# A change to a kernel

A Trainium2 kernel in raw Bass. Each change is traced through the code before it is run; then its result is given, and at the end why.

## The inputs

From the reference program:

~~~python
D_MODEL = 1024
BATCH = 1
SEQ = 512
DEPTH = 2
DEC_BATCH = 8
DEC_SEQ = 4
PAST_LEN = 4096
PAGE_SIZE = 128
ML_HEADS = 4
ML_DK = 64
ML_DV = 64
ML_W = ML_HEADS * ML_DV
GD_HEADS = 4
GD_DK = 128
GD_DV = 128
GD_KW = GD_HEADS * GD_DK
GD_VW = GD_HEADS * GD_DV
GD_CONV = 4
GD_CONV_CH = 2 * GD_KW + GD_VW
HG_HEADS = 4
HG_DK = 64
HG_DV = 64
HG_W = HG_HEADS * HG_DV
MIX_W = ML_W + GD_VW + HG_W
D_FF = -(-8 * D_MODEL // (3 * 256)) * 256
CHUNK = 64
EPS = 1e-6
NEG = -1e30
IN_SIZES = (ML_HEADS * ML_DK, ML_HEADS * ML_DK, ML_W, ML_W, ML_HEADS, ML_HEADS,
            GD_KW, GD_KW, GD_VW, GD_VW, GD_HEADS, GD_HEADS,
            HG_HEADS * HG_DK, HG_HEADS * HG_DK, HG_W, HG_W)
IN_WIDTH = sum(IN_SIZES)
kernel_name = 'hymba_style_mlstm_gdn_hgrn2_step'
_drawn_inputs = setup_inputs
def setup_inputs(seed: int = 0) -> dict:
    key = jax.random.key(seed)
    ks = jax.random.split(key, 24)
    f32 = jnp.float32
    def nrm(k, shape, scale):
        return jax.random.normal(k, shape, f32) * scale
    dt = jnp.exp(jax.random.uniform(ks[14], (DEPTH, GD_HEADS), f32, math.log(1e-3), math.log(0.1)))
    return {
        'x_prompt': nrm(ks[0], (BATCH, SEQ, D_MODEL), 1.0),
        'x_sample': nrm(ks[1], (DEC_BATCH, DEC_SEQ, D_MODEL), 1.0),
        'state_mlstm_C': nrm(ks[2], (DEPTH, DEC_BATCH, ML_HEADS, ML_DK, ML_DV), 0.1),
        'state_mlstm_n': jnp.abs(nrm(ks[3], (DEPTH, DEC_BATCH, ML_HEADS, ML_DK), 0.1)),
        'state_mlstm_m': nrm(ks[4], (DEPTH, DEC_BATCH, ML_HEADS), 0.5),
        'state_gdn_S': nrm(ks[5], (DEPTH, DEC_BATCH, GD_HEADS, GD_DK, GD_DV), 0.1),
        'state_gdn_conv': nrm(ks[6], (DEPTH, DEC_BATCH, GD_CONV - 1, GD_CONV_CH), 1.0),
        'state_hgrn_S': nrm(ks[7], (DEPTH, DEC_BATCH, HG_HEADS, HG_DK, HG_DV), 0.3),
        'norm1_w': 1.0 + nrm(ks[8], (DEPTH, D_MODEL), 0.02),
        'w_in': nrm(ks[9], (DEPTH, D_MODEL, IN_WIDTH), D_MODEL ** -0.5),
        'ml_i_bias': nrm(ks[10], (DEPTH, ML_HEADS), 0.1),
        'ml_f_bias': 3.0 + 3.0 * jax.random.uniform(ks[11], (DEPTH, ML_HEADS), f32),
        'ml_norm_w': 1.0 + nrm(ks[12], (DEPTH, ML_DV), 0.02),
        'gd_conv_w': nrm(ks[13], (DEPTH, GD_CONV, GD_CONV_CH), GD_CONV ** -0.5),
        'gd_A_log': jnp.log(jax.random.uniform(ks[15], (DEPTH, GD_HEADS), f32, 1.0, 16.0)),
        'gd_dt_bias': dt + jnp.log(-jnp.expm1(-dt)),
        'gd_norm_w': 1.0 + nrm(ks[16], (DEPTH, GD_DV), 0.02),
        'hg_lower_bounds': nrm(ks[17], (DEPTH, HG_HEADS * HG_DK), 0.1),
        'hg_norm_w': 1.0 + nrm(ks[18], (DEPTH, HG_DV), 0.02),
        'w_out': nrm(ks[19], (DEPTH, MIX_W, D_MODEL), MIX_W ** -0.5),
        'norm2_w': 1.0 + nrm(ks[20], (DEPTH, D_MODEL), 0.02),
        'w_gate_up': nrm(ks[21], (DEPTH, D_MODEL, 2 * D_FF), D_MODEL ** -0.5),
        'w_down': nrm(ks[22], (DEPTH, D_FF, D_MODEL), D_FF ** -0.5),
        'final_norm_w': 1.0 + nrm(ks[23], (D_MODEL,), 0.02),
    }
def setup_inputs(seed=0):
    import zlib
    import numpy as np
    out = dict(_drawn_inputs(seed))
    spreads = {}
    factors = {'ml_norm_w': 13.414,
     'gd_norm_w': 12.957,
     'hg_norm_w': 7.52,
     'norm2_w': 2.942,
     'final_norm_w': 8.462}
    for name, (base, spread) in spreads.items():
        noise = np.random.default_rng([zlib.crc32(name.encode()), seed]).standard_normal(out[name].shape)
        drawn = base * np.exp(spread * noise) if base else spread * noise
        out[name] = __import__('jax').numpy.asarray(drawn.astype(out[name].dtype))
    for name, factor in factors.items():
        out[name] = (out[name] * factor).astype(out[name].dtype)
    return out
~~~

## The kernel

This version passes the check below. Parts that the changes do not touch are left out, as marked.

~~~python
from contextlib import ExitStack, contextmanager
import numpy as np
import concourse.bass as bass
from concourse import mybir
F32 = mybir.dt.float32
F32R = mybir.dt.float32r
U32 = mybir.dt.uint32
ALU = mybir.AluOpType
ACT = mybir.ActivationFunctionType
AX = mybir.AxisListType
P = 128
D, SEQ, DEPTH, NSEQ, DSEQ = 1024, 512, 2, 8, 4
SAMP = NSEQ * DSEQ
TOK = SEQ + SAMP
HALF = TOK // 2
NT = SEQ // P + 1
H = 4
DKM, DKG, DKH = 64, 128, 64
CONV = 4
GT = 3 * H * DKG // P
KT = D // P
FF = 2816
FT = FF // P
MIX = H * (DKM + DKG + DKH)
EPS = 1e-6
# ... lines 26 to 28 left out
ML_QK, ML_VO, GD_QKV, GD_G, HG_QF, HG_IG = 0, 512, 1032, 2568, 3088, 3600
GROUP = 520
# ... lines 31 to 33 left out
LI, LF, GG, BETA = 0, 4, 8, 12
# ... lines 35 to 38 left out
def constants():
    s, t = np.meshgrid(np.arange(P), np.arange(P), indexing="ij")
    parts, at, n = [], {}, 0
    def put(name, a):
        nonlocal n
        at[name] = (n, a.shape[1])
# ... lines 45 to 71 left out
    sig = Signals(nc)
# ... lines 73 to 79 left out
def tile_rows(i):
    return SAMP if i == NT - 1 else P
class Memory:
    def __init__(self, nc, stack, const_at, n_const):
# ... lines 84 to 88 left out
        self.top = 0
        self.bank = [stack.enter_context(nc.psum_tensor(f"bank{i}", [P, 512], F32)) for i in range(8)]
# ... lines 91 to 93 left out
        self.hT_at = self.top
        self.hT = self.take(KT, TOK)
# ... lines 96 to 100 left out
        self.gdS = self.take(GT, NSEQ, CONV - 1 + DSEQ)
# ... lines 102 to 105 left out
        self.tokp = self.take(NT, 3, GROUP)
        self.act = self.view(work, FT, TOK)
        self.top, tokp_end = work + FT * TOK, self.top
        self.down_slab = self.take(SLOTS, 512)
        self.sq_sum, self.sq_spare = (self.view(self.top + i * TOK, TOK) for i in range(2))
        self.silu = self.take(4, HALF)
        self.rstd2 = self.take(TOK)
# ... lines 113 to 119 stand in the diff
        self.final_w = self.take(KT)
        self.mcol = self.take(4)
        self.mcol_s = self.take(4)
        self.S_gd = self.take(H, 1, DKG)
        self.m_ml = self.take(H, 1)
        assert self.top <= self.arena
# ... lines 126 to 131 left out
    def open_area(self):
        with self.tensor([ARENA], F32) as t:
            self.area = t
            at = self.words - 4 * (DKM + 1 + DKH)
# ... lines 136 to 147 left out
    def take(self, *shape):
        ap = self.view(self.top, *shape)
        self.top += int(np.prod(shape))
        assert self.top <= self.words
        return ap
    def c(self, name, rows=P):
        at, n = self.const_at[name]
        return self.const[0:rows, at:at + n]
def layer_rows(m):
# ... lines 157 to 166 stand in the diff
    with phase(nc) as (sig, block):
        @block.sync
        def _(sp):
            sp.dma_start(m.const, d["consts"]).then_inc(sig["const_loaded"], 16)
            for i in range(NT):
                src = d["x_prompt"][0, i * P:(i + 1) * P, :] if i < NT - 1 else \
                    d["x_sample"].rearrange("b t n -> (b t) n")
                sp.dma_start(xt[0:tile_rows(i), i, :], src).then_inc(sig[f"x{i}_loaded"], 16)
            sp.dma_start(lbr[0:2 * DEPTH, :],
# ... lines 176 to 181 stand in the diff
        @block.tensor
        def _(pe):
            pe.wait_ge(sig["const_loaded"], 16)
            pe.wait_ge(sig["bounds_loaded"], 16)
            pe.transpose(m.bank[0][:, 0:2 * DEPTH], lbr[0:2 * DEPTH, :], m.c("ident", 2 * DEPTH)[:, 0:2 * DEPTH]
                         ).then_inc(sig["bounds_turned"], 1)
            for i in range(NT):
                n = tile_rows(i)
                pe.wait_ge(sig[f"x{i}_loaded"], 16)
                for g in range(2):
# ... lines 192 to 194 left out
                    for k in range(4):
                        kt = 4 * g + k
                        mm = pe.transpose(m.bank[1 + u % 6][:, k * n:(k + 1) * n], xt[0:n, i, kt * P:(kt + 1) * P],
                                          m.c("ident", n)[:, 0:n])
# ... lines 199 to 204 stand in the diff
            dve.wait_ge(sig["bounds_turned"], 1)
            dve.tensor_copy(pr, b).then_inc(sig["bounds"], 1)
            dve.wait_ge(sig["bounds"], 1)
            dve.tensor_tensor(mx, pr[:, 0:2], pr[:, 2:4], ALU.max).then_inc(sig["bounds"], 1)
            dve.wait_ge(sig["bounds"], 2)
            for l in range(DEPTH):
# ... lines 211 to 225 left out
            for i in range(NT):
# ... lines 227 to 229 left out
                for step, left in enumerate((4, 2, 1)):
                    if step > 0:
                        dve.wait_ge(sig["halved"], 2 * i + step)
                    out = m.sq_sum[:, i * P:i * P + n].unsqueeze(1) if left == 1 else x[:, 0:left, 0:n]
# ... lines 234 to 240 stand in the diff
            act.wait_ge(sig["bounds_shifted"], DEPTH)
            act.activation(pr, m.lb, ACT.Exp).then_inc(sig["bounds_exp"], 1)
            for i in range(NT):
                n = tile_rows(i)
# ... lines 245 to 254 left out
def three_passes(pe, out, wH, wL, hH, hL, first, last):
    pe.matmul(out, wH, hH, start=first, stop=False)
    pe.matmul(out, wH, hL, start=False, stop=False)
    return pe.matmul(out, wL, hH, start=False, stop=last)
def rows_of(w, one, k, cols):
    return w[one, k * P:(k + 1) * P, cols].rearrange("o p n -> (o p) n")
class Slabs:
    def __init__(self, sig, raw, high, low):
        self.sig, self.raw, self.highs, self.lows = sig, raw, high, low
        self.slots = raw.shape[1]
    def all_free(self, pe):
        for s in range(self.slots):
            pe.sem_inc(self.sig[f"slot{s}_used"], 1)
    def all_split(self, dve):
        for s in range(self.slots):
            dve.sem_inc(self.sig[f"slot{s}_split"], 1)
    def load(self, sp, s, n, src, width=512):
        sp.wait_ge(self.sig[f"slot{s}_split"], n + 1)
        dst = self.raw[:, s, 0:width]
        if len(src.shape) == 3:
            dst = dst.rearrange("p (g n) -> p g n", g=src.shape[1])
        sp.dma_start(dst, src).then_inc(self.sig[f"slot{s}_loaded"], 16)
    def high(self, act, s, n, width=512, freed=None):
        act.wait_ge(self.sig[f"slot{s}_loaded"], 16 * n + 16)
        act.wait_ge(*(freed or (self.sig[f"slot{s}_used"], n + 1)))
        act.copy(self.highs[:, s, 0:width], self.raw[:, s, 0:width]).then_inc(self.sig[f"slot{s}_high"], 1)
    def low(self, dve, s, n, width=512):
        dve.wait_ge(self.sig[f"slot{s}_high"], n + 1)
        dve.tensor_tensor(self.lows[:, s, 0:width], self.raw[:, s, 0:width],
                          self.highs[:, s, 0:width].bitcast(F32), ALU.subtract
                          ).then_inc(self.sig[f"slot{s}_split"], 1)
    def wait(self, pe, s, n):
        pe.wait_ge(self.sig[f"slot{s}_split"], n + 2)
    def used(self, s):
        return self.sig[f"slot{s}_used"]
HALF_OF = (slice(0, HALF), slice(HALF, TOK))
def norm_square(act, m, sig, k, sq):
    act.activation(sq, m.x[:, k], ACT.Square).then_inc(sig["squares"], 1)
def norm_sum(dve, m, sig, k, sq):
    if k < KT:
# ... lines 295 to 297 left out
        total, more = sq[k % 2], sq[k]
    else:
        dve.wait_ge(sig["square_sum"], KT - 2)
        total, more = sq[0], sq[1]
    dve.tensor_tensor(total, total, more, ALU.add).then_inc(sig["square_sum"], 1)
def norm_total(pe, m, sig, total):
    for half in range(2):
        pe.matmul(m.bank[half][:, 0:HALF], m.c("ones"), total[:, HALF_OF[half]], start=True, stop=True
                  ).then_inc(sig["total"], 1)
def norm_rstd(act, m, sig, rstd):
    for half in range(2):
        act.wait_ge(sig["total"], half + 1)
        act.activation(rstd[:, HALF_OF[half]], m.bank[half][:, 0:HALF], ACT.Ln, scale=1.0 / D, bias=EPS
                       ).then_inc(sig["rstd_ln"], 1)
    act.wait_ge(sig["rstd_ln"], 2)
    act.activation(rstd, rstd, ACT.Exp, scale=-0.5).then_inc(sig["rstd"], 1)
class Moving:
    def __init__(self, sig, made, high, low):
        self.sig, self.made, self.highs, self.lows = sig, made, high, low
    def high(self, act, k, wait=True):
        if wait:
            act.wait_ge(self.sig["h_made"], k + 1)
        act.copy(self.highs[:, k], self.made[:, k]).then_inc(self.sig["h_high"], 1)
    def low(self, dve, k, base=0):
        dve.wait_ge(self.sig["h_high"], base + k + 1)
        dve.tensor_tensor(self.lows[:, k], self.made[:, k], self.highs[:, k].bitcast(F32), ALU.subtract
                          ).then_inc(self.sig["h_split"], 1)
def norm_apply(dve, m, sig, h, w, rstd, behind, base=0):
    dve.wait_ge(sig["rstd"], 1)
    for k in range(KT + 1):
        if k < KT:
            dve.scalar_tensor_tensor(out=h.made[:, k], in0=m.x[:, k], scalar=w[:, k:k + 1], in1=rstd,
                                     op0=ALU.mult, op1=ALU.mult).then_inc(sig["h_made"], 1)
        if k > 0:
            h.low(dve, k - 1, base)
            behind(k - 1)
def feature_group(pe, m, sig, slabs, h, n, g, h_base=None, begin=0):
    for k in range(begin, KT):
        slabs.wait(pe, k, n)
        if h_base is not None:
            pe.wait_ge(sig["h_split"], h_base + k + 1)
        for b in range(8):
            t, half = b // 2, b % 2
            if k == 0:
                pe.wait_ge(sig["first_banks_read" if b < 4 else "last_banks_read"], 4 * g + b % 4 + 1)
            tile = slice(t * P, (t + 1) * P)
            mm = three_passes(pe, m.bank[b][:, 0:HALF], slabs.highs[:, k, tile], slabs.lows[:, k, tile],
                              h.highs[:, k, HALF_OF[half]], h.lows[:, k, HALF_OF[half]], k == 0, k == KT - 1)
            if k == KT - 1:
                mm.then_inc(sig["bank_done"], 1)
            elif b == 7:
# ... lines 349 to 373 stand in the diff
    END = NT - 1
    units, flat_units = [], [(n, p) for n in range(len(FLAT)) for p in range(NT)]
    while flat_units:
        at = len(units)
        units.append(("norm", at // 4 - 1) if at in (4, 8, 12, 16) else ("flat", flat_units.pop(0)))
    norm_sq = [m.view(bufs_at + i * SEQ, SEQ) for i in range(2)]
    low_part = m.view(bufs_at + 2 * SEQ, GROUP)
# ... lines 381 to 384 left out
    with parts, phase(nc) as (sig, block):
        def tensor(shape, dtype):
            return parts.enter_context(m.tensor(shape, dtype))
        slabs = Slabs(sig, tensor([KT, GROUP], F32), tensor([KT, GROUP], F32R), tensor([KT, GROUP], F32R))
        h = Moving(sig, made, tensor([KT, TOK], F32R), tensor([KT, TOK], F32R))
# ... lines 390 to 406 stand in the diff
            for key, name, n in (("ibias", "ml_i_bias", 4), ("fbias", "ml_f_bias", 4), ("negA", "gd_A_log", 4),
                                 ("dtb", "gd_dt_bias", 4), ("mlw", "ml_norm_w", 64), ("hgw", "hg_norm_w", 64),
                                 ("gdw", "gd_norm_w", 128)):
                sp.dma_start(rows[key], bc(d[name][one, :], P, n)).then_inc(sig["small_loaded"], 16)
            for n, c0 in enumerate((ML_QK, HG_QF) + tuple(c0 for _, c0, _ in FLAT)):
                for k in range(KT):
# ... lines 413 to 431 stand in the diff
                feature_group(pe, m, sig, slabs, h, g, g)
            for u, (kind, what) in enumerate(units, FIRST):
                pe.wait_ge(sig["first_banks_read" if u % 4 < 2 else "last_banks_read"],
                           2 * (u // 4 * 2 + u % 2) + 2)
                if kind == "norm":
                    for half in range(2):
                        pe.wait_ge(sig["norm_squares"], 2 * what + half + 1)
                        pe.matmul(m.bank[2 * (u % 4) + half][:, :], m.c("ones"), norm_sq[half], start=True, stop=True
                                  ).then_inc(sig["bank_done"], 1)
# ... lines 441 to 443 left out
                w2 = FLAT[n][2] // 2
                n_tok, tokens = tile_rows(i), slice(i * P, i * P + tile_rows(i))
                for k in range(KT):
                    if p == 0:
                        slabs.wait(pe, k, NF + n)
                    for half in range(2):
                        cols = slice(half * w2, (half + 1) * w2)
# ... lines 451 to 461 left out
                        if k == KT - 1:
                            mm.then_inc(sig["bank_done"], 1)
                        elif p == END and half == 1:
                            mm.then_inc(slabs.used(k), 1)
        def evacuate(eng, copy, mine):
# ... lines 467 to 478 stand in the diff
            def plain(g, to):
                features(g, lambda t: to[:, t, 0:SEQ], lambda t: to[:, t, SEQ:])
            def sample_unit(u, place, w2):
# ... lines 482 to 504 stand in the diff
                    return
                if (u % 4) // 2 != mine:
                    return
# ... lines 508 to 515 stand in the diff
            mine_behind = 1 - mine
            def step(g, evac):
                for k in range(6):
                    split(k, g + 1)
# ... lines 520 to 531 left out
            def deltanet():
# ... lines 533 to 535 left out
            def others():
# ... lines 537 to 539 left out
                for u, (kind, what) in enumerate(units, FIRST):
# ... lines 541 to 544 left out
                    place, _, width = FLAT[n]
# ... lines 546 to 556 left out
        def _(act):
            def convolve(t):
# ... lines 559 to 561 left out
            def norm(u, a):
# ... lines 563 to 570 left out
            def activations(n, p):
                if (n, p) == (0, 2):
                    act.wait_ge(sig["first_banks_read"], 4 + 4 * NF)
                    act.wait_ge(sig["last_banks_read"], 4 + 4 * NF)
                    act.activation(m.hgF[:, 0:2, :], m.hgF[:, 0:2, :], ACT.Silu)
                    act.activation(m.hgF[:, 2:4, :], m.hgF[:, 2:4, :], ACT.Sigmoid)
                elif p == 1 and n > 0:
                    act.wait_ge(sig["first_banks_read"], banks_read(False, last_unit(n - 1)))
                    act.wait_ge(sig["last_banks_read"], banks_read(True, last_unit(n - 1)))
                    if n == 1:
                        act.wait_ge(sig["sample_added"], 1)
# ... lines 582 to 586 left out
            def squares(a):
                if 2 * a >= 2 * H:
                    return
                for half in range(2):
                    if a > 0:
                        act.wait_ge(sig["normed"], 2 * a - 1 + half)
                    act.activation(norm_sq[half], m.gdF[:, 2 * a + half, CONV - 1:], ACT.Square
# ... lines 594 to 622 stand in the diff
                    dve.wait_ge(sig[f"conv{b}_stored"], t // 2)
                for tap in range(CONV):
                    src, w = m.gdF[:, t, tap:tap + SEQ], taps[:, tap, t:t + 1]
                    if tap == 0:
                        dve.tensor_scalar(acc[b], src, w, None, ALU.mult).then_inc(sig[f"conv{b}"], 1)
# ... lines 628 to 631 left out
            def norm(u, a):
                for half in range(2) if a >= 0 else ():
                    t = 2 * a + half
                    dve.wait_ge(sig["inverse_norm"], t + 1)
                    x = m.gdF[:, t, CONV - 1:]
                    dve.scalar_tensor_tensor(out=x, in0=x, scalar=DKG ** -0.5 if t < H else 1.0, in1=norm_sq[half],
# ... lines 638 to 669 stand in the diff
            pool.tensor_copy(last[:, :, 0:3], m.gdF[:, :, SEQ:SEQ + 3]).then_inc(sig["last_taken"], 1)
            for t in range(GT):
                cp = pool.tensor_copy(last[:, t, 3:27].rearrange("p (b j) -> p b j", b=NSEQ), m.gdS[:, t, :, DSEQ:])
            cp.then_inc(sig["last_taken"], 1)
            pool.wait_ge(sig["rows_placed"], 1)
            for j in range(CONV):
# ... lines 676 to 679 left out
                pool.tensor_tensor(dst, m.gdS[:, :, :, j:j + DSEQ], wj, ALU.mult).then_inc(sig["tap_scaled"], 1)
# ... lines 681 to 690 left out
def prep_phase(nc, m, d, l):
    one = bass.ds(l, 1)
    last = m.last
    m.top = m.arena + 6 * H * P
# ... lines 695 to 766 left out
    m.top = m.gdF_at
# ... lines 768 to 772 left out
def spread_tiles(m):
    n = 2 * SAMP + NSEQ * (2 * SAMP + DSEQ) - SAMP
    at = m.tokp_at
# ... lines 776 to 781 left out
def load_states(sp, m, d, l, st, sig):
    one = bass.ds(l, 1)
# ... lines 784 to 791 left out
        half, pair = slice(64 * (h % 2), 64 * (h % 2) + 64), h // 2
# ... lines 793 to 797 left out
def store_head(sp, d, l, st, who, h, sig):
    one = bass.ds(l, 1)
    odd = h % 2
    half, pair = slice(64 * odd, 64 * odd + 64), h // 2
# ... lines 802 to 818 left out
def chunk_phase(nc, m, st, nseq, c, d=None, l=None, prompt=None):
    sample = c is None
# ... lines 821 to 828 left out
    ident = m.c("ident", T)[:, 0:T]
    ones = m.c("ones")
    rows = layer_rows(m)
    def low(lv):
        return m.c(f"low{lv}", T)[:, 0:T]
# ... lines 834 to 841 left out
    m.top = m.arena
    padded = m.take(6, H, T)
    m.top = m.arena + 3 * H * P
# ... lines 845 to 853 left out
    at = m.top
    AM = [t4(), t4()]
    first = m.top
# ... lines 857 to 915 left out
    with phase(nc) as (sig, block):
# ... lines 917 to 927 left out
        def _(act):
            def rstd(ms, n, ready, name):
# ... lines 930 to 937 left out
            def norm(i):
# ... lines 939 to 1576 left out
CHUNKS = SEQ // P
def recurrence_phase(nc, m, d, l):
    T, W = P, H * P
    rows = layer_rows(m)
    ident, ones, upto, never = m.c("ident"), m.c("ones"), m.c("upto"), m.c("never")
# ... lines 1582 to 1600 left out
    def products(bank):
        x = bank.rearrange("p (h z t) -> p z h t", h=2, z=2)
        return x[:, 0], x[:, 1]
    def merged(ap):
        return ap.rearrange("p a b -> p (a b)")
    m.top = m.arena
# ... lines 1607 to 1627 left out
    cols = m.take(2, CHUNKS, 8)
# ... lines 1629 to 1633 left out
    S, C, Sh, mp = m.S_gd, m.C_ml, m.S_hg, m.m_ml
# ... lines 1635 to 1637 left out
    at = lambda c: slice(c * P, (c + 1) * P)
# ... lines 1639 to 1641 left out
    PER = {"p1": 6, "p1_taken": 6, "p2": 6, "turned": 5, "Y": 5, "X": 7, "An": 4, "kdec": 4, "bv": 4, "r": 4,
           "scores": LEVELS, "hacc": LEVELS + 1, "att": 2, "wexp": 4, "lk": LEVELS - 1, "lq": LEVELS, "bH": 2, "D": LEVELS, "lev": 2,
           "ekd": 2, "hqp": 2, "mqp": 2, "M": 4, "mW": 2, "den": 3, "h": 4, "S": 4, "C": 4, "Sh": 4,
           "ml_ms": 4, "gd_ms": 4, "hg_ms": 4, "mix": 12, "mix_turned": 2, "mix_taken": 2, "vext": 2}
    with phase(nc) as (sig, block):
# ... lines 1647 to 1890 left out
        def _(act):
# ... lines 1892 to 1970 left out
            def weighted_values(c):
# ... lines 1972 to 1974 left out
                for h in range(H):
                    act.activation(bv[c % 2][:, h], B2[:, h * DKG:(h + 1) * DKG], ACT.Copy,
                                   scale=m.gates[:, c, BETA + h:BETA + h + 1]).then_inc(sig["bv"], 1)
# ... lines 1978 to 2018 left out
            def outputs(c):
# ... lines 2020 to 2022 left out
                for h in range(H):
                    act.activation(mix[:, h * DKM:(h + 1) * DKM], mog[:, h * DKM:(h + 1) * DKM], ACT.Copy,
                                   scale=ms[:, h:h + 1]).then_inc(sig["mix"], 1)
# ... lines 2026 to 2131 left out
        def _(dve):
# ... lines 2133 to 2210 left out
            def hg_operands(c, lv):
# ... lines 2212 to 2221 left out
                by = bc(lev[:, 1, lv].rearrange("p (j k n) -> p j k n", j=2, n=n).unsqueeze(2), P, 2, 2, 64 // n, n)
# ... lines 2223 to 2305 left out
            def gd_gated(c):
# ... lines 2307 to 2309 left out
                first = H * DKM
                mul(mix[:, first:first + H * DKG], B4, tok(1, c, OG1, H * DKG)).then_inc(sig["gd_gated"], 1)
            def hg_gated(c):
# ... lines 2313 to 2315 left out
                first = H * (DKM + DKG)
# ... lines 2317 to 2330 left out
            dve.tensor_copy(cols, B7[:, 0:64].rearrange("p (a c n) -> p a c n", a=2, n=8)).then_inc(sig["cols"], 1)
# ... lines 2332 to 2413 left out
def output_phase(nc, m, d, l, st):
    one = bass.ds(l, 1)
# ... lines 2416 to 2418 left out
    silu, rstd = m.silu, m.rstd2
# ... lines 2420 to 2434 left out
    with parts, phase(nc) as (sig, block):
        def tensor(shape, dtype):
            return parts.enter_context(m.tensor(shape, dtype))
        slabs = Slabs(sig, m.down_slab, tensor([SLOTS, 512], F32R), tensor([SLOTS, 512], F32R))
        h = Moving(sig, m.hT, tensor([KT, TOK], F32R), tensor([KT, TOK], F32R))
        first = (tensor([TOK], F32R), tensor([TOK], F32R))
# ... lines 2441 to 2443 left out
        def _(sp):
            for k in range(KT):
                sp.dma_start(slabs.raw[:, k, :], rows_of(d["w_out"], one, k, slice(512, 1024))
                             ).then_inc(sig[f"slot{k}_loaded"], 16)
# ... lines 2448 to 2452 left out
            for k in range(KT):
                sp.sem_inc(sig[f"slot{k}_loaded"], 16)
# ... lines 2455 to 2459 left out
            store_head(sp, d, l, st, "s", 2, sig)
            load_group(2, range(4))
            store_head(sp, d, l, st, "s", 3, sig)
            store_maxima(sp, d, l, "s", m.mcol_s[DSEQ - 1:SAMP:DSEQ, :], sig)
# ... lines 2464 to 2474 stand in the diff
                    mm = pe.matmul(m.bank[b][:, 0:HALF], w[:, 0, b // 2 * P:(b // 2 + 1) * P], x[:, 0, HALF_OF[b % 2]],
                                   start=w is slabs.highs and x is h.highs, stop=False)
                return mm
            pe.wait_ge(sig["h_high"], 1)
            pe.wait_ge(sig["slot0_high"], 1)
            products(slabs.highs, h.highs)
            pe.wait_ge(sig["h_split"], 1)
            products(slabs.highs, h.lows)
            slabs.wait(pe, 0, 0)
            products(slabs.lows, h.highs).then_inc(slabs.used(0), 1)
        def first_gate_group(pe):
            EARLY, SPARE = 4, (6, 7)
            def part(k, banks):
                for b in banks:
                    t, half = b // 2, b % 2
                    if k == 0:
                        pe.wait_ge(sig["first_banks_read" if b < 4 else "last_banks_read"], 4 * OUT + b % 4 + 1)
                    tile = slice(t * P, (t + 1) * P)
                    mm = three_passes(pe, m.bank[b][:, 0:HALF], slabs.highs[:, k, tile], slabs.lows[:, k, tile],
                                      h.highs[:, k, HALF_OF[half]], h.lows[:, k, HALF_OF[half]], k == 0, k == KT - 1)
                    if k == KT - 1:
                        mm.then_inc(sig["bank_done"], 1)
                    elif b == 7:
                        mm.then_inc(slabs.used(k), 1)
# ... lines 2499 to 2515 left out
        def _(pe):
# ... lines 2517 to 2523 left out
            with pe.Fori(0, 2) as j:
                for k in range(FT):
# ... lines 2526 to 2528 left out
                    for b in range(8):
# ... lines 2530 to 2534 left out
                        high, low = (x[:, HALF_OF[half]] for x in act_parts(k))
# ... lines 2536 to 2544 left out
            pool.sem_inc(sig["first_banks_read"], 4)
            pool.sem_inc(sig["last_banks_read"], 4)
            pool.sem_inc(sig["products"], 4)
# ... lines 2548 to 2559 left out
        def _(act):
            def high(k, n):
                first = isinstance(n, int) and n == 0
                slabs.high(act, k, n, freed=(sig["bank_done"], 8 * n) if k == KT - 1 and not first else None)
# ... lines 2564 to 2618 left out
            def square(k):
                g, t = DOWN0 + k // 4, k % 4
                act.wait_ge(sig["first_banks_read" if t < 2 else "last_banks_read"], 4 * g + 4 + 2 * (t % 2) + 2)
# ... lines 2622 to 2628 left out
        def _(dve):
            def low(s, n):
                slabs.low(dve, s, n)
            def low_down(e):
                slabs.low(dve, *slot_fill(e))
            def tile(e):
                dve.wait_ge(sig["act_high"], e + 1)
                high, low = act_parts(e % FT)
                dve.tensor_tensor(low, m.act[:, e % FT], high.bitcast(F32), ALU.subtract
                                  ).then_inc(sig["act_split"], 1)
            def add(g, j):
                for b in range(8):
                    dve.wait_ge(sig["bank_done"], 8 * g + b + 1)
                    x = m.x[:, 4 * j + b // 2, HALF_OF[b % 2]]
# ... lines 2643 to 2649 stand in the diff
                    dve.wait_ge(sig["bank_done"], 8 * g + b + 1)
                    dve.wait_ge(sig["last_banks_read"], 4 * g + b + 1)
                    dve.wait_ge(sig["products"], 4 * (g - OUT) + b + 1)
                    dve.tensor_tensor(silu[:, b, :], m.bank[b][:, 0:HALF], rstd[:, HALF_OF[b % 2]], ALU.mult
                                      ).then_inc(sig["first_banks_read"], 1)
                for b in range(4):
                    dve.wait_ge(sig["bank_done"], 8 * g + 4 + b + 1)
                    out = m.act[:, bass.ds(2 * (g - OUT) + b // 2, 1), HALF_OF[b % 2]]
                    dve.tensor_tensor(out.rearrange("p o n -> p (o n)"), m.bank[4 + b][:, 0:HALF], rstd[:, HALF_OF[b % 2]],
                                      ALU.mult).then_inc(sig["last_banks_read"], 1)
            def product(g):
                for b in range(4):
                    dve.wait_ge(sig["gate_silu"], 4 * (g - OUT) + b + 1)
                    dve.wait_ge(sig["last_banks_read"], 4 * g + b + 5)
                    x = m.act[:, bass.ds(2 * (g - OUT) + b // 2, 1), HALF_OF[b % 2]].rearrange("p o n -> p (o n)")
                    dve.tensor_tensor(x, silu[:, b, :], x, ALU.mult).then_inc(sig["products"], 1)
            for k in range(KT):
                h.low(dve, k)
                dve.wait_ge(sig[f"slot{k}_high"], 1)
                dve.tensor_tensor(slabs.lows[:, k, :], ahead(m, k), slabs.highs[:, k, :].bitcast(F32), ALU.subtract
                                  ).then_inc(sig[f"slot{k}_split"], 1)
# ... lines 2671 to 2731 left out
def final_phase(nc, m, d):
    m.top = m.arena
    y = m.take(NT, D)
    rstd = m.take(NT)
    with phase(nc) as (sig, block):
# ... lines 2737 to 2763 left out
        def scale(i):
# ... lines 2765 to 2795 left out
def build(nc, d, const_at, n_const):
    with ExitStack() as stack:
# ... lines 2798 to 2801 left out
        for l in range(DEPTH):
            input_phase(nc, m, d, l)
            with m.open_area():
                prep_phase(nc, m, d, l)
                prompt = {"S_gd": m.S_gd, "C_ml": m.C_ml, "S_hg": m.S_hg, "m_ml": m.m_ml}
# ... lines 2807 to 2831 left out
    for name, shape in _OUTS:
# ... lines 2833 to 2836 left out
~~~

## The check

Each version is built for the chip and then run in the instruction-level simulator with its race detector on. The run must end, and the outputs must be finite and agree with the reference within bounds. A version can fail by a data race, a semaphore race, a deadlock, NaN or inf, wrong values, a read of memory that it has not written, or a refusal by the build. The simulator fills memory that was never written with NaN and refuses most reads of bytes that still belong to an earlier tile.

## Change 1, to the kernel above

~~~diff
--- before.py
+++ after.py
@@ -113,7 +113,7 @@
         assert self.top <= tokp_end
         self.top = tokp_end
         self.gates = self.take(NT, 16)
-        self.colw = self.take(64)
+        self.cols = self.take(DEPTH, 64)
         self.lb = self.take(DEPTH * 2)
         self.rows = self.take(16 + 64 + 64 + 128)
         self.lbl = self.take(2)
@@ -157,10 +157,25 @@
     r = m.rows
     return {"ibias": r[:, 0:4], "fbias": r[:, 4:8], "negA": r[:, 8:12], "dtb": r[:, 12:16],
             "mlw": r[:, 16:80], "hgw": r[:, 80:144], "gdw": r[:, 144:272]}
+AHEAD = 2
+OLD = NSEQ * (CONV - 1)
+def input_views(m):
+    keep, m.top = m.top, m.hT_at
+    acc = [m.take(SEQ) for _ in range(AHEAD)]
+    bufs_at = m.top
+    bufs = m.take(GT * P)
+    m.take(8)
+    rest, m.top = m.top, keep
+    return acc, bufs_at, bufs, rest
+def load_ahead(sp, m, d, l, sig):
+    acc, _, bufs, _ = input_views(m)
+    for k in range(AHEAD):
+        sp.dma_start(acc[k], d["w_in"][l, k * P:(k + 1) * P, GD_QKV:GD_QKV + 512]).then_inc(sig["ahead_loaded"], 16)
+    sp.dma_start(bufs[0:OLD, :], d["state_gdn_conv"][l].rearrange("b j n -> (b j) n")).then_inc(sig["ahead_loaded"], 16)
 def setup_phase(nc, m, d):
     m.top = m.arena
     xt = m.take(NT, D)
-    lbr, fwr = m.take(P), m.take(P)
+    lbr, fwr, lwr = m.take(P), m.take(P), m.take(P)
     pr = m.take(DEPTH * 2)
     mx, sm = m.take(2), m.take(2)
     sq = [m.take(KT, P) for _ in range(2)]
@@ -176,6 +191,15 @@
                          d["hg_lower_bounds"].rearrange("l (j p) -> (l j) p", p=P)).then_inc(sig["bounds_loaded"], 16)
             sp.dma_start(fwr[0:KT, :], d["final_norm_w"].rearrange("(k p) -> k p", p=P)
                          ).then_inc(sig["final_loaded"], 16)
+            for l in range(DEPTH):
+                at = 64 * l
+                sp.dma_start(lwr[at:at + 48, :], d["gd_conv_w"][l].rearrange("j (t p) -> (j t) p", p=P)
+                             ).then_inc(sig["layer_rows_loaded"], 16)
+                for first, name in ((48, "norm1_w"), (56, "norm2_w")):
+                    sp.dma_start(lwr[at + first:at + first + KT, :], d[name][l].rearrange("(k p) -> k p", p=P)
+                                 ).then_inc(sig["layer_rows_loaded"], 16)
+            load_ahead(sp, m, d, 0, sig)
+            sp.wait_ge(sig["ahead_loaded"], 16 * (AHEAD + 1))
         @block.gpsimd
         def _(pool):
             pool.memset(m.tokp[:, NT - 1], 0.0).then_inc(sig["last_tile_cleared"], 1)
@@ -199,6 +223,8 @@
                     mm.then_inc(sig["x_turned"], 1)
             pe.wait_ge(sig["final_loaded"], 16)
             pe.transpose(m.bank[7][:, 0:KT], fwr[0:KT, :], m.c("ident", KT)[:, 0:KT]).then_inc(sig["final_turned"], 1)
+            pe.wait_ge(sig["layer_rows_loaded"], 16 * 3 * DEPTH)
+            pe.transpose(m.bank[7][:, P:2 * P], lwr, m.c("ident")).then_inc(sig["layer_rows_turned"], 1)
         @block.vector
         def _(dve):
             b = m.bank[0][:, 0:2 * DEPTH]
@@ -234,7 +260,9 @@
                     dve.tensor_tensor(out, x[:, 0:left, 0:n], x[:, left:2 * left, 0:n], ALU.add
                                       ).then_inc(sig["halved" if left > 1 else "summed"], 1)
             dve.wait_ge(sig["final_turned"], 1)
+            dve.wait_ge(sig["layer_rows_turned"], 1)
             dve.tensor_copy(m.final_w, m.bank[7][:, 0:KT])
+            dve.tensor_copy(m.cols.rearrange("p l n -> p (l n)"), m.bank[7][:, P:2 * P])
         @block.scalar
         def _(act):
             nc.scalar.preload_act_table_set(EXP_LN)
@@ -349,25 +377,21 @@
                 mm.then_inc(slabs.used(k), 1)
 def input_phase(nc, m, d, l):
     one = bass.ds(l, 1)
-    keep, m.top = m.top, m.hT_at
-    wrows = m.take(P)
-    acc = [m.take(SEQ) for _ in range(2)]
+    acc, bufs_at, bufs, rest = input_views(m)
+    keep, m.top = m.top, rest
     last = m.last = m.take(GT, 27)
-    bufs_at = m.top
-    bufs = m.take(GT * P)
-    m.take(8)
     sacc, stmp = m.take(GT, NSEQ, DSEQ), m.take(GT, NSEQ, DSEQ)
-    rstd = m.take(TOK)
+    rstd, rcol = m.take(TOK), m.take(8)
     assert m.top <= m.hT_at + KT * TOK
     m.top = keep
     made = m.view(m.tokp_at, KT, TOK)
     rows = layer_rows(m)
-    taps = m.colw[:, 0:48].rearrange("p (j t) -> p j t", j=CONV)
-    OLD = NSEQ * (CONV - 1)
+    taps = m.cols[:, l, 0:48].rearrange("p (j t) -> p j t", j=CONV)
+    norm_w = m.cols[:, l, 48:56]
     NF = 5
     FLAT = ((1, GD_G, 520), (0, ML_VO, 520), (2, HG_IG, 512))
     widths = [512] * NF + [w for _, _, w in FLAT]
-    PER = 5
+    PER = 4
     parts = ExitStack()
     FIRST = 4 * NF
     ORDER = (0, NT - 1, *range(1, NT - 1))
@@ -390,17 +414,12 @@
         both_parts = tensor([KT, 2 * SAMP], F32R)
         @block.sync
         def _(sp):
-            for at, name in ((48, "norm1_w"), (56, "norm2_w")):
-                sp.dma_start(wrows[at:at + KT, :], d[name][one].rearrange("o (k p) -> (o k) p", p=P)
-                             ).then_inc(sig["rows_loaded"], 16)
-            sp.dma_start(wrows[0:48, :], d["gd_conv_w"][one].rearrange("o j (t p) -> (o j t) p", p=P)
-                         ).then_inc(sig["rows_loaded"], 16)
             w = d["w_in"]
-            for k in range(KT):
-                slabs.load(sp, k, 0, rows_of(w, one, k, slice(GD_QKV, GD_QKV + 512)))
-                if k == 1:
-                    sp.dma_start(bufs[0:OLD, :], d["state_gdn_conv"][one].rearrange("o b j n -> (o b j) n")
-                                 ).then_inc(sig["stored_rows_loaded"], 16)
+            for k in range(AHEAD, KT):
+                sp.dma_start(slabs.raw[:, k, 0:512], rows_of(w, one, k, slice(GD_QKV, GD_QKV + 512))
+                             ).then_inc(sig[f"slot{k}_loaded"], 16)
+            for k in range(AHEAD):
+                sp.sem_inc(sig[f"slot{k}_loaded"], 16)
             with sp.Fori(1, 3) as j:
                 for k in range(KT):
                     slabs.load(sp, k, j, rows_of(w, one, k, bass.ds(j * 512 + GD_QKV, 512)))
@@ -413,19 +432,58 @@
                     width = widths[3 + n]
                     slabs.load(sp, k, 3 + n, rows_of(w, one, k, slice(c0, c0 + width)), width)
             sp.wait_ge(sig["small_loaded"], 7 * 16)
+        def first_group(pe):
+            EARLY, SPARE = 4, (6, 7)
+            def products(w, x):
+                for b in range(6):
+                    mm = pe.matmul(m.bank[b][:, 0:HALF], w[:, 0, b // 2 * P:(b // 2 + 1) * P], x[:, 0, HALF_OF[b % 2]],
+                                   start=w is slabs.highs and x is h.highs, stop=False)
+            def part(k, banks):
+                for b in banks:
+                    t, half = b // 2, b % 2
+                    tile = slice(t * P, (t + 1) * P)
+                    mm = three_passes(pe, m.bank[b][:, 0:HALF], slabs.highs[:, k, tile], slabs.lows[:, k, tile],
+                                      h.highs[:, k, HALF_OF[half]], h.lows[:, k, HALF_OF[half]], k == 0, k == KT - 1)
+                    if k == KT - 1:
+                        mm.then_inc(sig["bank_done"], 1)
+                    elif b == 7:
+                        mm.then_inc(slabs.used(k), 1)
+            def ready(k):
+                slabs.wait(pe, k, 0)
+                pe.wait_ge(sig["h_split"], k + 1)
+            pe.wait_ge(sig["h_high"], 1)
+            pe.wait_ge(sig["slot0_high"], 1)
+            products(slabs.highs, h.highs)
+            pe.wait_ge(sig["h_split"], 1)
+            products(slabs.highs, h.lows)
+            slabs.wait(pe, 0, 0)
+            products(slabs.lows, h.highs)
+            slabs.all_free(pe)
+            for k in range(1, EARLY):
+                ready(k)
+                part(k, range(6))
+            pe.wait_ge(sig["rows_placed"], 1)
+            for half in range(2):
+                pe.matmul(m.bank[SPARE[half]][:, 0:HALF], m.c("ones"), m.sq_sum[:, HALF_OF[half]], start=True, stop=True
+                          ).then_inc(sig["total"], 1)
+            for i in range(NT):
+                n = tile_rows(i)
+                mm = pe.matmul(m.bank[7][0:n, HALF + i:HALF + i + 1], m.sq_sum[:, i * P:i * P + n], m.c("ones")[:, 0:1],
+                               start=True, stop=True)
+            mm.then_inc(sig["total"], 1)
+            pe.wait_ge(sig["rstd_ln"], 4)
+            for k in range(EARLY):
+                part(k, SPARE)
+            for k in range(EARLY, KT):
+                ready(k)
+                part(k, range(8))
         @block.tensor
         def _(pe):
-            slabs.all_free(pe)
-            norm_total(pe, m, sig, m.sq_sum)
-            pe.wait_ge(sig["rows_loaded"], 48)
-            pe.transpose(m.bank[7][:, 0:64], wrows[0:64, :], m.c("ident", 64)[:, 0:64]).then_inc(sig["rows_turned"], 1)
-            pe.wait_ge(sig["stored_rows_loaded"], 16)
             for t in range(GT):
                 mm = pe.transpose(m.bank[6][:, t * OLD:(t + 1) * OLD], bufs[0:OLD, t * P:(t + 1) * P],
                                   m.c("ident", OLD)[:, 0:OLD])
             mm.then_inc(sig["stored_rows_turned"], 1)
-            pe.wait_ge(sig["rstd_ln"], 2)
-            feature_group(pe, m, sig, slabs, h, 0, 0, h_base=0)
+            first_group(pe)
             with pe.Fori(1, 3) as j:
                 feature_group(pe, m, sig, slabs, h, j, j)
             for g in range(3, NF):
@@ -467,12 +525,20 @@
             read = sig[("first_banks_read", "last_banks_read")[mine]]
             lows_taken = [0]
             def features(g, prompt, sample):
-                for t in (2 * mine, 2 * mine + 1):
+                def times_rstd(out, bank, cols):
+                    bank, by = (x.rearrange("p (b n) -> p b n", b=NSEQ) if len(out.shape) == 3 else x
+                                for x in (bank, rstd[:, cols]))
+                    return eng.tensor_tensor(out, bank, by, ALU.mult)
+                if mine == 0:
+                    return
+                eng.wait_ge(sig["rstd"], 1)
+                for t in range(4):
+                    taken = sig["first_banks_read" if t < 2 else "last_banks_read"]
                     eng.wait_ge(sig["bank_done"], 8 * g + 2 * t + 1)
-                    copy(prompt(t)[:, 0:HALF], m.bank[2 * t][:, 0:HALF]).then_inc(read, 1)
+                    times_rstd(prompt(t)[:, 0:HALF], m.bank[2 * t][:, 0:HALF], slice(0, HALF)).then_inc(taken, 1)
                     eng.wait_ge(sig["bank_done"], 8 * g + 2 * t + 2)
-                    copy(prompt(t)[:, HALF:SEQ], m.bank[2 * t + 1][:, 0:SEQ - HALF])
-                    copy(sample(t), m.bank[2 * t + 1][:, SEQ - HALF:HALF]).then_inc(read, 1)
+                    times_rstd(prompt(t)[:, HALF:SEQ], m.bank[2 * t + 1][:, 0:SEQ - HALF], slice(HALF, SEQ))
+                    times_rstd(sample(t), m.bank[2 * t + 1][:, SEQ - HALF:HALF], slice(SEQ, TOK)).then_inc(taken, 1)
             def conv(g):
                 features(g, lambda t: m.gdF[:, bass.ds(4 * g + t, 1), CONV - 1:].rearrange("p a n -> p (a n)"),
                          lambda t: m.gdS[:, bass.ds(4 * g + t, 1), :, CONV - 1:].rearrange("p a b n -> p (a b) n"))
@@ -482,23 +548,27 @@
                 ours = (u % 4) // 2 == mine
                 if not ours and mine == 0:
                     return
+                by = rcol[0:SAMP, NT - 1:NT]
                 for half in range(2) if ours else ():
                     bank = m.bank[2 * (u % 4) + half]
                     to = m.tokp[0:SAMP, NT - 1, place, half * w2:(half + 1) * w2]
                     eng.wait_ge(sig["bank_done"], 2 * u + half + 1)
                     if mine == 0:
-                        copy(to, bank[0:SAMP, 0:w2])
-                        copy(low_part[0:SAMP, half * w2:(half + 1) * w2], bank[SAMP:2 * SAMP, 0:w2]).then_inc(read, 1)
+                        copy(to, bank[0:SAMP, 0:w2], by)
+                        eng.copy(low_part[0:SAMP, half * w2:(half + 1) * w2], bank[SAMP:2 * SAMP, 0:w2]).then_inc(read, 1)
                     else:
                         sums = sig["sample_lows"]
-                        copy(to, bank[SAMP:2 * SAMP, 0:w2]).then_inc(sums, 1)
-                        lows_taken[0] += 1
+                        eng.tensor_copy(to, bank[SAMP:2 * SAMP, 0:w2]).then_inc(sums, 1)
+                        eng.wait_ge(sums, lows_taken[0] + 1)
+                        eng.tensor_tensor(to, to, bank[0:SAMP, 0:w2], ALU.add).then_inc(sums, 1)
+                        lows_taken[0] += 2
                         eng.wait_ge(sums, lows_taken[0])
-                        eng.tensor_tensor(to, to, bank[0:SAMP, 0:w2], ALU.add).then_inc(read, 1)
+                        copy(to, to, by).then_inc(read, 1)
                 if not ours:
                     to = m.tokp[0:SAMP, NT - 1, place, 0:2 * w2]
                     eng.wait_ge(sig["first_banks_read"], banks_read(False, u))
-                    eng.tensor_tensor(to, to, low_part[0:SAMP, 0:2 * w2], ALU.add).then_inc(sig["sample_added"], 1)
+                    eng.scalar_tensor_tensor(out=to, in0=low_part[0:SAMP, 0:2 * w2], scalar=by, in1=to,
+                                             op0=ALU.mult, op1=ALU.add).then_inc(sig["sample_added"], 1)
             def unit(u, i, place, w2):
                 if i == NT - 1:
                     sample_unit(u, place, w2)
@@ -508,8 +578,8 @@
                 n = tile_rows(i)
                 for half in range(2):
                     eng.wait_ge(sig["bank_done"], 2 * u + half + 1)
-                    copy(m.tokp[0:n, i, place, half * w2:(half + 1) * w2], m.bank[2 * (u % 4) + half][0:n, 0:w2]
-                         ).then_inc(read, 1)
+                    copy(m.tokp[0:n, i, place, half * w2:(half + 1) * w2], m.bank[2 * (u % 4) + half][0:n, 0:w2],
+                         rcol[0:n, i:i + 1]).then_inc(read, 1)
             return conv, plain, unit
         def stream(eng, split, copy, mine, convolve, norm, behind):
             conv, plain, unit = evacuate(eng, copy, mine)
@@ -594,29 +664,42 @@
                                    ).then_inc(sig["norm_squares"], 1)
             def high(k, n, freed=None, width=512):
                 slabs.high(act, k, n, width, freed)
-            act.sem_inc(sig["first_banks_read"], 4)
+            for k in range(KT):
+                if k < AHEAD:
+                    act.copy(slabs.highs[:, k, 0:512], acc[k]).then_inc(sig[f"slot{k}_high"], 1)
+                else:
+                    act.wait_ge(sig[f"slot{k}_loaded"], 16)
+                    act.copy(slabs.highs[:, k, 0:512], slabs.raw[:, k, 0:512]).then_inc(sig[f"slot{k}_high"], 1)
+                h.high(act, k)
             nc.scalar.preload_act_table_set(EXP_LN)
-            norm_rstd(act, m, sig, rstd)
-            slabs.high(act, 0, 0)
-            for k in range(KT):
-                h.high(act, k)
-                if k + 1 < KT:
-                    slabs.high(act, k + 1, 0)
-            deltanet, others = stream(act, high, act.copy, 0, convolve, norm, activations)
+            act.wait_ge(sig["total"], 3)
+            lasts = ((P, slice(0, NT - 1)), (SAMP, slice(NT - 1, NT)))
+            for half in range(2):
+                act.activation(rstd[:, HALF_OF[half]], m.bank[6 + half][:, 0:HALF], ACT.Ln, scale=1.0 / D, bias=EPS
+                               ).then_inc(sig["rstd_ln"], 1)
+            for n, cols in lasts:
+                act.activation(rcol[0:n, cols], m.bank[7][0:n, HALF + cols.start:HALF + cols.stop], ACT.Ln,
+                               scale=1.0 / D, bias=EPS).then_inc(sig["rstd_ln"], 1)
+            act.wait_ge(sig["rstd_ln"], 4)
+            act.activation(rstd, rstd, ACT.Exp, scale=-0.5).then_inc(sig["rstd"], 1)
+            for n, cols in lasts:
+                act.activation(rcol[0:n, cols], rcol[0:n, cols], ACT.Exp, scale=-0.5).then_inc(sig["rcol"], 1)
+            def scaled(out, bank, by):
+                return act.activation(out, bank, ACT.Copy, scale=by)
+            deltanet, others = stream(act, high, scaled, 0, convolve, norm, activations)
             deltanet()
             act.copy(both_parts[:, :, 0:SAMP], h.highs[:, :, SEQ:]).then_inc(sig["sample_parts"], 1)
             act.wait_ge(sig["h_split"], KT)
             act.copy(both_parts[:, :, SAMP:], h.lows[:, :, SEQ:]).then_inc(sig["sample_parts"], 1)
             act.wait_ge(sig["last_taken"], 2)
+            act.wait_ge(sig["rcol"], 2)
             others()
             act.wait_ge(sig["tap_added"], CONV - 1)
             act.activation(m.gdC.rearrange("p t n -> p (t n)"), sacc.rearrange("p t b n -> p (t b n)"), ACT.Silu)
         @block.vector
         def _(dve):
-            def copy(o, i):
-                if len(o.shape) == 3:
-                    i = i.rearrange("p (b n) -> p b n", b=NSEQ)
-                return dve.tensor_copy(o, i)
+            def scaled(out, bank, by):
+                return dve.tensor_scalar(out, bank, by, None, ALU.mult)
             def convolve(t):
                 b = t % 2
                 if t >= 2:
@@ -638,32 +721,36 @@
                                              op0=ALU.mult, op1=ALU.mult).then_inc(sig["normed"], 1)
             def low(k, n, freed=None, width=512):
                 slabs.low(dve, k, n, width)
-            slabs.all_split(dve)
-            dve.wait_ge(sig["rows_turned"], 1)
-            dve.tensor_copy(m.colw, m.bank[7][:, 0:64]).then_inc(sig["colw_ready"], 1)
-            def place_rows():
-                dve.wait_ge(sig["stored_rows_turned"], 1)
-                dve.tensor_copy(m.gdS[:, :, :, 0:CONV - 1],
-                                m.bank[6][:, 0:GT * OLD].rearrange("p (t b j) -> p t b j", t=GT, b=NSEQ)
-                                ).then_inc(sig["rows_placed"], 1)
-                dve.wait_ge(sig["rows_placed"], 1)
-                dve.sem_inc(sig["last_banks_read"], 4)
-            def behind(k):
-                if k == 0:
-                    slabs.low(dve, 0, 0)
-                    place_rows()
-                if k + 1 < KT:
-                    slabs.low(dve, k + 1, 0)
-            dve.wait_ge(sig["colw_ready"], 1)
-            norm_apply(dve, m, sig, h, m.colw[:, 48:56], rstd, behind)
-            deltanet, others = stream(dve, low, copy, 1, convolve, norm, lambda n, i: None)
+            def made(k):
+                dve.tensor_scalar(h.made[:, k], m.x[:, k], norm_w[:, k:k + 1], None, ALU.mult
+                                  ).then_inc(sig["h_made"], 1)
+            made(0)
+            made(1)
+            for k in range(KT):
+                h.low(dve, k)
+                dve.wait_ge(sig[f"slot{k}_high"], 1)
+                dve.tensor_tensor(slabs.lows[:, k, 0:512], acc[k] if k < AHEAD else slabs.raw[:, k, 0:512],
+                                  slabs.highs[:, k, 0:512].bitcast(F32), ALU.subtract
+                                  ).then_inc(sig[f"slot{k}_split"], 1)
+                if k + 2 < KT:
+                    made(k + 2)
+                if k == 1:
+                    dve.wait_ge(sig["stored_rows_turned"], 1)
+                    dve.tensor_copy(m.gdS[:, :, :, 0:CONV - 1],
+                                    m.bank[6][:, 0:GT * OLD].rearrange("p (t b j) -> p t b j", t=GT, b=NSEQ)
+                                    ).then_inc(sig["rows_placed"], 1)
+            deltanet, others = stream(dve, low, scaled, 1, convolve, norm, lambda n, i: None)
             deltanet()
             dve.wait_ge(sig["first_banks_read"], 16)
             dve.wait_ge(sig["last_banks_read"], 16)
             dve.wait_ge(sig["window_empty"], 1)
+            dve.wait_ge(sig["rcol"], 2)
             others()
         @block.gpsimd
         def _(pool):
+            slabs.all_split(pool)
+            pool.sem_inc(sig["first_banks_read"], 4)
+            pool.sem_inc(sig["last_banks_read"], 4)
             pool.memset(m.gdF[:, :, 0:CONV - 1], 0.0).then_inc(sig["window_empty"], 1)
             pool.wait_ge(sig["first_banks_read"], 16)
             pool.wait_ge(sig["last_banks_read"], 16)
@@ -2464,11 +2551,16 @@
             load_group(2, range(4, KT))
             with sp.Fori(3, UP) as j:
                 load_group(j, range(KT))
+            if l + 1 < DEPTH:
+                sp.wait_ge(sig["h_split"], 2 * KT)
+                load_ahead(sp, m, d, l + 1, sig)
             with sp.Fori(0, 2) as j:
                 for k in range(FT):
                     s, n = slot_fill(k)
                     slabs.load(sp, s, n + 2 * j, rows_of(d["w_down"], one, k, bass.ds(j * 512, 512)))
             sp.wait_ge(sig["state_stored"], STORES)
+            if l + 1 < DEPTH:
+                sp.wait_ge(sig["ahead_loaded"], 16 * (AHEAD + 1))
         def first_products(pe):
             def products(w, x):
                 for b in range(8):
@@ -2643,7 +2735,7 @@
                     dve.tensor_tensor(x, x, m.bank[b][:, 0:HALF], ALU.add
                                       ).then_inc(sig["first_banks_read" if b < 4 else "last_banks_read"], 1)
             def made(k):
-                dve.tensor_scalar(m.hT[:, k], m.x[:, k], m.colw[:, 56 + k:57 + k], None, ALU.mult
+                dve.tensor_scalar(m.hT[:, k], m.x[:, k], m.cols[:, l, 56 + k:57 + k], None, ALU.mult
                                   ).then_inc(sig["h_made"], 1)
             def scaled(g):
                 for b in range(4):
~~~

### Trace

1. The diff in order.
- Memory: `colw` (64 words) becomes `cols` (DEPTH×64).
- New `input_views` and `load_ahead`: `acc`, `bufs`, `ahead_loaded`.
- Setup: `lwr`, 6 row DMAs, a transpose into bank 7 columns 128:256, a copy to `m.cols`.
- Input layout: `rest`, `rcol`, `taps`, `norm_w`, `PER` 5 to 4.
- SP: slots 0 and 1 get a `sem_inc`.
- PE: `first_group` uses banks 0-7, `total` and `rstd_ln`.
- Evacuation: DVE takes all feature banks, times `rstd`; flat units are scaled by `rcol`.
- ACT and DVE starts are rewritten; Pool seeds the bank and split semaphores.
- Output: SP prefetches for layer l+1; `made` reads `m.cols`.

2. Layout. `acc` takes 1024 words from `hT_at`, `bufs` 1536, then 8. `rest` adds `last` 324, `sacc` and `stmp` 768, `rstd` 544 and `rcol` 8: 4212 in all, against KT·TOK = 4352. `low_part` ends at 1024+520 = 1544 = 1536+8 past `bufs_at`. Both fit. `cols` grows by 64 words.

3. Setup rows. Layer l fills rows 64l..64l+47 with taps, +48 with norm1 and +56 with norm2. Two layers fill all 128 rows, so the transpose reads no unwritten row. `wait_ge(sig["layer_rows_loaded"], 16 * 3 * DEPTH)` asks 96, the total of six DMAs. The x transposes use banks 1..6, so bank 7 holds only the final-norm and layer rows. DVE waits for both transposes before reading. Row j·12+t becomes column j·12+t, as `taps` expects. Closed.

4. Prefetch. Setup works from `m.arena`, while `hT_at` lies below it by the order of takes and `assert self.top <= self.arena`. In output, `sp.wait_ge(sig["h_split"], 2 * KT)` asks 16: eight splits of the mixed rows and eight of the norm2 rows. Each `low` waits for its `high`, so both readers of `hT` shown are finished at 16. SP waits for `ahead_loaded` 48 in the same phase, the sum of three DMAs, so no partial count is trusted. Whether a left-out scratch lies in `hT` cannot be told.

5. Early `made`. It covers `tokp_at` to +4352 and is now written before PE reads `m.sq_sum`. Do they overlap? `sq_sum` starts at work+11968+SLOTS·512. The takes from `gdF` are 6180+672+384; two [4,TOK] feature tensors of 2176 would put `tokp_at` at work+11588 and the end of `made` at work+15940. Even eight slots give 16064. The exact takes are left out, but the printed sizes indicate no overlap.

6. Slots. For k≥2 the DMA adds 16; for k=0,1 SP adds 16. The load with j=1 waits `split` ≥ 2, Pool's 1 plus DVE's 1, then `high` waits `loaded` ≥ 32. For slot 0, `all_free` gives `used` 1 and `part(0, SPARE)` gives 2, so `high(0,1)` follows banks 6 and 7. Slots 1..3 do likewise; slots 4..6 increment at b=7. Slot 7 increments only `bank_done`, as in `feature_group`. DVE reads `acc[k]` after `slot{k}_high`, so later convolution writes follow ACT's read; DVE's waits for 16 on both bank semaphores put them after its own read. Closed.

7. Deadlock at the start? DVE makes 0 and 1. ACT copies slot 0, then h 0. DVE splits both and makes 2. At k=7 ACT needs made 7, issued after DVE's k=5. DVE's one PE wait, `stored_rows_turned`, is fed by unconditional transposes. PE needs `rows_placed`, issued at DVE's k=1. ACT reaches `total` ≥ 3 after its copies; PE gives three increments before waiting `rstd_ln` ≥ 4, which ACT gives by 2+2. No cycle.

8. Banks 6 and 7. The stored rows occupy 288 columns of bank 6; PE waits `rows_placed` before overwriting. Bank 7 holds 272 columns of totals and columns 272..276 of per-token sums. The Trainium skill's PSUM page says `first_mm` clears bits over the bank but leaves data, so each start=True column product leaves the totals readable. ACT reads finish before `rstd_ln` 4, and `part(0, SPARE)` restarts both banks. Banks 0-5 start only with high×high. Sums come out right.

9. Scaling. The norm factor is per token, so it commutes with the projection. Prompt columns split at 272 and 512; the sample slice 240:272 matches `rstd` 512:544, both shaped [8,4] for `gdS`. Row units use `rcol[0:n, i:i+1]`; rows 0:128 of columns 0..3 and 0:32 of column 4 are written. In sample units on ACT, the high part is scaled and the low part is scaled by the `scalar_tensor_tensor`. On DVE the raw parts are summed, then scaled; `sample_lows` runs 1, 2, then 3, 4, matching `lows_taken`. Each vector instruction has at most one PSUM tensor. Both engines wait `rcol` ≥ 2.

10. Same-engine reads. DVE now writes all of `gdF` and later convolves it. The waits for 16 on both bank semaphores (4 + 3·4) stand between, and all those increments before the flat units are DVE's or the seed. Pool waits the same values.

11. Mixed incrementers. `first_banks_read` is now raised by DVE for groups 0..4 and by ACT for flat units. Seed 4 plus 20 gives 24. Unit 20 waits 22, met once DVE has read banks 0 and 1 of group 4. Unit 21 waits 24. Could ACT's two increments for unit 20 stand in for DVE's reads of banks 2 and 3? ACT must first see `bank_done` of unit 20, whose k=7 product needs `slabs.wait(pe, 7, 5)`, DVE's split of slot 7 for n=5. If group 4 is evacuated before that split, DVE's order closes the gap. The printed part shows only splits 0..5 first; the rest is left out. Slot 7 frees last, at the end of the group, so a split after the evacuation fits, but is not shown.

12. `activations(0,2)` waits 24 on both semaphores. ACT's own units can fill the first, but `last_banks_read` is DVE's besides the seed; 24 there means DVE finished t=3 of group 4, hence also t=0 and 1. `hgF` is safe.

13. `PER` falls to 4; its uses are left out. The table preload now follows plain copies; the ScalarE page says copy is in every set. The `Copy` activation with a per-partition scale is legal.

14. Weighing. No printed line gives a certain fault. The riskiest access is unit 21's write to banks 2 and 3, closed through DVE's slot-7 split if it follows the evacuation; a failure there would be a semaphore race. The forecast is a pass, with doubt on that and on `PER`.

Verdict before the run: it passes the check (chance of passing: 66 in 100).

### Result

The version passed the check. It also gave the right result on a Trainium2 chip.

## Why change 1 passed

A near version failed with a data race:

~~~text
PsumBankConflict: PSUM bank conflict (core 0): DVE READ(bank7) and the earlier PE WRITE(bank7) both use PSUM bank 7, partitions 0-31, and nothing orders them: the earlier instruction is PE instruction #43 and engine DVE is only synchronized with PE instructions through #42.
Prior Instruction I-130 :  PE Matmult wait:S[layer_rows_loaded]>=96 out=[dt.float32@bank7_set+128:[[512, 128], [1, 128]]] in=[dt.float32@sbuf_set:[[31444, 128], [1, 128]], dt.float32@arena1_set+5376:[[21756, 128], [1, 128]]] start_tensor_calc=True stop_tensor_calc=True is_transpose=True tile_size=(128, 128) tile_position=(0, 0)  update:S[layer_rows_turned]++1
[cut]
~~~

From that version to this one:

~~~diff
--- before.py
+++ after.py
@@ -261,6 +261,6 @@
                                       ).then_inc(sig["halved" if left > 1 else "summed"], 1)
             dve.wait_ge(sig["final_turned"], 1)
+            dve.wait_ge(sig["layer_rows_turned"], 1)
             dve.tensor_copy(m.final_w, m.bank[7][:, 0:KT])
-            dve.wait_ge(sig["layer_rows_turned"], 1)
             dve.tensor_copy(m.cols.rearrange("p l n -> p (l n)"), m.bank[7][:, P:2 * P])
         @block.scalar
~~~

The rule is the PSUM page's: two engines must not access one bank × quadrant at the same time, even at disjoint columns. The message names bank 7 and partitions 0-31 and gives no overlapping columns.

In setup, PE writes bank 7 twice: the final-norm transpose into columns 0:8, then the new `lwr` transpose into 128:256. DVE reads bank 7 twice, for `m.final_w` and `m.cols`. The second PE write waits only for `layer_rows_loaded` ≥ 96, so `final_turned` does not hold it back from DVE's first read. The kernel keeps both waits ahead of both copies: `dve.wait_ge(sig["layer_rows_turned"], 1)` stands before `dve.tensor_copy(m.final_w, ...)`.

The near version had that wait between the copies. Its message names PE #43, shown as I-130 with `wait:S[layer_rows_loaded]>=96`, the `lwr` transpose, and says DVE was synchronized only through #42. By count, one bounds transpose, 5·8 = 40 of `xt` and then `fwr`, #42 is the `fwr` transpose, and the unordered read is the `m.final_w` copy, since the `m.cols` copy already followed the wait. The columns are disjoint, so only bank sharing makes it a fault. On a chip the page gives `PSUM_COLLISION` and wrong reads if the two overlap in time; the near version's chip behaviour is not run. Before this change only the final-norm transpose wrote bank 7 there, and `final_turned` covered it.

The trace in hindsight. Step 3 decided it: "DVE waits for both transposes before reading" is the ordering whose loss broke the near version, though the step does not say that the disjoint `final_w` read also needs it. Recounted: 4212 words against 4352, 96 for six DMAs, 288 columns in bank 6, 22 and 24 for units 20 and 21. Step 5 rests on left-out takes and an assumed slot count, step 11 on the unprinted evacuation of group 4, step 13 on unprinted uses of `PER`. The simulator pass settles these for the checker, and the correct chip result shows no harm in that run. The final ranking put unit 21 first; the near fault lay in setup.

To carry over. When a change adds a second PE write to a PSUM bank that another engine reads, check that every read of that bank, disjoint columns included, is ordered against the new write.
